# A change to a kernel

A Trainium2 kernel in raw Bass. Each change is traced through the code before it is run; then its result is given, and at the end why.

## The inputs

From the reference program:

~~~python
D_MODEL = 1024
BATCH = 1
SEQ = 256
DEPTH = 4
N_MIXERS = 3
N_A = (DEPTH + 2) // 3
N_B = (DEPTH + 1) // 3
N_C = DEPTH // 3
BLOCK = 128
N_META = 16
PAD = BLOCK - N_META
NEG = -1e30
DEEPNORM_ALPHA = (2.0 * DEPTH) ** 0.25
DEEPNORM_BETA = (8.0 * DEPTH) ** -0.25
LN_EPS = 1e-5
RMS_EPS = 1e-6
FOX_HEADS = 16
FOX_HEAD_DIM = 64
FOX_GATE_BIAS = 4.0
SWA_Q_HEADS = 16
SWA_KV_HEADS = 2
SWA_HEAD_DIM = 64
WINDOW = 128
ROPE_THETA = 500000.0
ROPE_DIM = SWA_HEAD_DIM // 4
MLA_HEADS = 16
MLA_Q_LORA = 384
MLA_KV_LORA = 256
MLA_NOPE = 64
MLA_ROPE = 32
MLA_V = 64
MLA_ROPE_THETA = 10000.0
D_FF = 2816
CONV_W = 3
kernel_name = "hybrid_fox_swa_mla_convffn_trunk"
~~~

The reference program's inputs, by name, type and shape:

~~~text
x: float32 [1, 256, 1024]
meta_tokens: float32 [16, 1024]
ln1_g: float32 [4, 1024]
ln1_b: float32 [4, 1024]
ln2_g: float32 [4, 1024]
ln2_b: float32 [4, 1024]
fox_w_in: float32 [2, 1024, 3088]
fox_b_f: float32 [2, 16]
fox_w_o: float32 [2, 1024, 1024]
swa_w_in: float32 [1, 1024, 1280]
swa_sinks: float32 [1, 16]
swa_w_o: float32 [1, 1024, 1024]
mla_w_a: float32 [1, 1024, 672]
mla_g_q: float32 [1, 384]
mla_g_kv: float32 [1, 256]
mla_w_uq: float32 [1, 384, 1536]
mla_w_ukv: float32 [1, 256, 2048]
mla_w_o: float32 [1, 1024, 1024]
ffn_w_in: float32 [4, 1024, 5632]
ffn_conv_w: float32 [4, 3, 5632]
ffn_conv_b: float32 [4, 5632]
ffn_w_out: float32 [4, 2816, 1024]
~~~

## The kernel

This version passes the check below. Parts that the changes do not touch are left out, as marked.

~~~python
from contextlib import ExitStack
import numpy as np
import concourse.bass as bass
from concourse import mybir
F32 = mybir.dt.float32
F32R = mybir.dt.float32r
ALU = mybir.AluOpType
ACT = mybir.ActivationFunctionType
P = 128
D = 1024
DC = D // P
SEQ = 256
N_META = 16
T = SEQ + N_META
DEPTH = 4
ALPHA = (2.0 * DEPTH) ** 0.25
# ... lines 17 to 19 left out
HEADS = 16
# ... lines 21 to 24 left out
D_FF = 2816
FC = D_FF // P
FA = 13
SPLIT = (FA + 1) // 2
# ... lines 29 to 34 stand in the diff
SCOL = (0, 16, 160, 432)
SW = SCOL[3]
PCOL = (0, P, 3 * P)
# ... lines 38 to 43 left out
class Stage:
    def __init__(self, name, panels, units, body=None):
        self.name, self.panels, self.units = name, panels, units
        self.body = body or len(panels)
        self.turns = len(panels) // self.body
        self.body_units = units // self.turns
    def new_units(self, j):
        before = {u for p in self.panels[:j] for u, _, _ in p}
        return sorted({u for u, _, _ in self.panels[j]} - before)
def whole(name, n, body=None):
    return Stage(name, [[(j, k, k) for k in range(DC)] for j in range(n)], n, body)
# ... lines 55 to 57 left out
DOWN_TILES = (8, 7, 7)
def down(name):
    one = [(u, t, sum(DOWN_TILES[:u]) + t) for u in range(3) for t in range(DOWN_TILES[u])]
# ... lines 61 to 67 stand in the diff
FFN = [whole("up", 2 * FC, 4), down("down")]
def plan():
    u = p = 0
# ... lines 71 to 79 left out
LAYERS, N_UNITS, N_PANELS = plan()
ROPES = [sum({"fox": 0, "swa": 1 + 8, "mla": 1 + 4}[k] for k in KINDS[:a + 1]) for a in range(DEPTH)]
def const_columns():
    at, n = {}, 0
# ... lines 84 to 90 left out
        at[name] = (n, n + width)
# ... lines 92 to 94 left out
def build_program(nc, x, weights, consts, out):
    with ExitStack() as ctx:
        def sb(name, shape, dt=F32):
            return ctx.enter_context(nc.sbuf_tensor(name, shape, dt))
        def sem(name):
            return ctx.enter_context(nc.semaphore(name))
        h = sb("h", [P, DC, T])
        h_hi = sb("h_hi", [P, DC, T], F32R)
        h_lo = sb("h_lo", [P, DC, T], F32R)
# ... lines 104 to 108 left out
        q_all = sb("q_all", [P, DC, T])
        q_rope = sb("q_rope", [P, 4, T])
        v_tok = sb("v_tok", [P, 3, D])
        raw = [sb(f"raw{s}", [P, UNIT]) for s in range(RING)]
        w_hi = [sb(f"w_hi{s}", [P, UNIT], F32R) for s in range(RING)]
        w_lo = [sb(f"w_lo{s}", [P, UNIT], F32R) for s in range(RING)]
# ... lines 115 to 121 left out
        sink_exp = sb("sink_exp", [P, 2, 3])
        rinv = sb("rinv", [P, 2, 3])
        y = sb("y", [P, 4, T])
        gated = sb("gated", [P, T])
# ... lines 126 to 137 stand in the diff
        gate_w = c("gate_w").rearrange("p (n k m) -> p n k m", n=2, k=DC)
        x_view = x.rearrange("k p t -> p k t")
        raw_landed = [sem(f"raw_landed{s}") for s in range(RING)]
        x_landed, const_landed, out_stored = sem("x_landed"), sem("const_landed"), sem("out_stored")
# ... lines 142 to 151 stand in the diff
        o_hi, o_split = sem("o_hi"), sem("o_split")
        v_turned, v_copied = sem("v_turned"), sem("v_copied")
        ones_row, decay_moved = sem("ones_row"), sem("decay_moved")
        gate_done, gate_act, decay_done = sem("gate_done"), sem("gate_act"), sem("decay_done")
        swapped, roped = sem("swapped"), sem("roped")
        lat_sq, lat_sum, lat_std, lat_scaled, lat_hi, lat_ready = (
            sem(n) for n in ("lat_sq", "lat_sum", "lat_std", "lat_scaled", "lat_hi", "lat_ready"))
        conv_begun, silu_done, gate_mul, hid_hi_done, hid_ready = (
            sem(n) for n in ("conv_begun", "silu_done", "gate_mul", "hid_hi_done", "hid_ready"))
        dve_own, act_own, pool_own = sem("dve_own"), sem("act_own"), sem("pool_own")
        class Own:
# ... lines 163 to 165 left out
            def turn(self, i, per, first=0):
                if not self.looping:
                    self.base += self.k
                self.i, self.per, self.k, self.looping = i, per, 0, True
                self.off = self.base - first * per
            def turned(self, turns):
                assert self.k == self.per, (self.k, self.per)
                self.base += turns * self.per
                self.k, self.looping = 0, False
            def link(self, ins):
                ins.then_inc(self.s, 1)
                self.k += 1
                value = self.i * self.per + (self.off + self.k) if self.looping else self.base + self.k
                self.eng.wait_ge(self.s, value)
        def bank(p):
            return ps[:, p % BANKS, 0:T]
        def at(buf, i):
            return buf[:, i, :] if isinstance(i, int) else \
                buf[:, bass.ds(i, 1), :].rearrange("p o t -> p (o t)")
# ... lines 185 to 189 left out
        def turns(eng, n, emit, first=0):
            if n - first == 1:
                emit(first)
            elif n > first:
                with eng.Fori(first, n) as i:
                    emit(i)
        block = ctx.enter_context(nc.Block())
        @block.sync
        def _(sp):
            sp.dma_start(h[:], x_view).then_inc(x_landed, 16)
            sp.dma_start(raw[0][:], weights[0]).then_inc(raw_landed[0], 16)
            sp.dma_start(cst[:], consts).then_inc(const_landed, 16)
            for u in range(1, RING):
                sp.dma_start(raw[u][:], weights[u]).then_inc(raw_landed[u], 16)
            def unit(u, s):
                sp.wait_ge(lo_ready, u - (RING - 1))
                src = weights[u] if isinstance(u, int) else weights[bass.ds(u, 1)].rearrange("a p n -> p (a n)")
                sp.dma_start(raw[s][:], src).then_inc(raw_landed[s], 16)
            full = N_UNITS // RING
            with sp.Fori(1, full) as i:
                for s in range(RING):
                    unit(i * RING + s, s)
# ... lines 212 to 218 stand in the diff
        def _(pe):
            def panel(s, u0, p0, i, j, rhs, ready=None):
                pn = i * s.body + (p0 + j)
                b = bank(p0 + j)
                if not (isinstance(pn, int) and pn < BANKS):
                    pe.wait_ge(bank_free, pn - (BANKS - 1))
                tiles = s.panels[j]
                new = set(s.new_units(j))
                for n, (u, t, k) in enumerate(tiles):
                    un = i * s.body_units + (u0 + u)
                    first = u in new
# ... lines 230 to 236 stand in the diff
                    xhi, xlo = rhs(k)
                    m = pe.matmul(b, whi, xhi, start=n == 0, stop=False)
                    if first and not (isinstance(un, int) and un == 0):
                        m.then_inc(w_used, 1)
# ... lines 241 to 256 stand in the diff
                return h_hi[:, k, :], h_lo[:, k, :]
            def from_first(k):
                return hid_hi[:, k, :], hid_lo[:, k, :]
            def from_latent(first):
                return lambda k: (hid_hi[:, LAT + first + k, :], hid_lo[:, LAT + first + k, :])
            def from_hidden(k):
                return hidden(0, k), hidden(1, k)
            def norm_ready(n):
                return lambda k: pe.wait_ge(h_ready, 8 * n + k + 1)
            n_v = [0]
            def turn_values(layer, n, stage):
                s, _, p0 = LAYERS[layer][stage]
                pe.wait_ge(bank_free, p0 + len(s.panels))
                for m in range(n):
                    b = ps[:, 4 + m % 2]
                    if m >= 2:
                        pe.wait_ge(v_copied, n_v[0] + m - 1)
                    for ch in (2, 0, 1):
                        a, e = ch * P, min(T, (ch + 1) * P)
                        t = pe.transpose(b[0:e - a, ch * P:(ch + 1) * P], q_all[:, m, a:e], ident)
                    t.then_inc(v_turned, 1)
                n_v[0] += n
            def attention(a, kind):
                rows = K_ROWS[kind]
                h0 = HEADS * a
                def step(i, j, scoring=True, turning=True, mixing=True):
# ... lines 283 to 298 left out
                    if turning:
# ... lines 300 to 304 left out
                        def turn(col, ch, key, keys_n=P):
                            q = CHUNKS[ch][1] - CHUNKS[ch][0]
                            c0 = PCOL[ch] + key
                            return pe.transpose(b[0:keys_n, col:col + q], pr[0:q, c0:c0 + keys_n], ident[0:q, 0:q])
# ... lines 309 to 325 left out
                    step(0, j, turning=j >= 3, mixing=False)
                with pe.Fori(1, 4) as i:
                    for j in range(4):
# ... lines 329 to 351 stand in the diff
                    m.then_inc(gate_done, 1)
                    gemm(a, "k", from_h)
                    pe.wait_ge(decay_moved, 16 * (n_fox + 1))
                    pe.wait_ge(ones_row, n_fox + 1)
# ... lines 356 to 382 stand in the diff
                    n_swap[0] += 1
                    for k in range(5):
                        pe.wait_ge(lat_sq, k + 1)
                        pe.matmul(ps[:, 5 if k < 3 else 6, 0:T], ones, y[:, k % 4, :],
# ... lines 387 to 389 left out
                    turn_values(a, 8, "v")
                    pe.wait_ge(v_copied, n_v[0])
# ... lines 392 to 402 stand in the diff
                pe.wait_ge(bank_free, LAYERS[a]["o"][2])
                if ROPES[a]:
# ... lines 405 to 416 stand in the diff
            def split_hi(u):
                u, slot, rounds = u
                act.wait_ge(raw_landed[slot], rounds * 16)
                if not (isinstance(u, int) and u < RING):
                    act.wait_ge(w_used, u - (RING - 1))
                act.activation(w_hi[slot][:], raw[slot][:], ACT.Copy).then_inc(hi_ready, 1)
            def units_of(layer, name, i, j):
                s, u0, _ = LAYERS[layer][name]
                for u in s.new_units(j):
                    first = u0 + u + AHEAD
# ... lines 427 to 431 left out
            def gemm(layer, name, evac=None, links=0, straight=False):
                s, _, p0 = LAYERS[layer][name]
                def turn(i):
                    own.turn(i, links)
                    for j in range(s.body):
                        for u in units_of(layer, name, i, j):
                            split_hi(u)
                        if evac is not None:
                            evac(i, j, i * s.body + (p0 + j))
                if straight:
                    for i in range(s.turns):
                        turn(i)
                else:
                    turns(act, s.turns, turn)
                own.turned(s.turns)
# ... lines 447 to 455 left out
            def attention(a, kind):
                h0 = HEADS * a
                def step(i, j, exping=True, copying=True, outputs=True):
# ... lines 459 to 468 left out
                    if exping:
# ... lines 470 to 477 left out
                        for ch, (lo, hi) in enumerate(CHUNKS):
                            r = hi - lo
                            ins = act.activation(probs[0:r, j, PCOL[ch]:PCOL[ch] + hi],
                                                 scores[0:r, s, SCOL[ch]:SCOL[ch + 1]], ACT.Exp,
                                                 bias=stats[0:r, s, 1, ch:ch + 1],
                                                 accum_out=stats[0:r, s, 2, ch:ch + 1])
                        ins.then_inc(exped, 1)
                    if outputs and j % 2 == 1:
                        act.wait_ge(mixed, hn + (h0 - 3))
                        act.activation(at(hid_hi, i * 2 + (j - 5) // 2), ps[:, 6 + ((j - 5) // 2) % 2, 0:T],
                                       ACT.Copy).then_inc(o_hi, 1)
                for j in range(4):
                    step(0, j, copying=j >= 3, outputs=False)
                first = 1
                if a == 0:
                    for j in range(4):
                        step(1, j)
                    first = 2
                with act.Fori(first, 4) as i:
                    for j in range(4):
# ... lines 498 to 516 stand in the diff
            for u in range(AHEAD):
                split_hi((u, u, 1))
            act.wait_ge(const_landed, 16)
            act.wait_ge(init_done, 8)
# ... lines 521 to 527 stand in the diff
                    act.wait_ge(gate_done, n_fox + 1)
                    gb = CONST["gate_b"][0] + n_fox
                    bias = cst[0:16, gb:gb + 1]
                    act.activation(z, ps[0:16, 6, 0:T], ACT.Identity, bias=bias)
                    own.link(act.activation(mag, ps[0:16, 6, 0:T], ACT.Abs, bias=bias))
                    own.link(act.activation(e, mag, ACT.Exp, scale=-1.0))
                    own.link(act.activation(u1, e, ACT.Identity, bias=1.0))
                    act.activation(lnu, u1, ACT.Ln).then_inc(gate_act, 1)
# ... lines 536 to 544 stand in the diff
                    pa = LAYERS[a]["a"][2]
                    act.wait_ge(bank_free, pa + 5)
                    for k in range(5):
                        if k >= 4:
                            act.wait_ge(lat_sum, k - 3)
                        act.activation(y[:, k % 4, :], q_all[:, k, :], ACT.Square).then_inc(lat_sq, 1)
                    for k, (width, at_sum) in enumerate(((Q_LORA, 3), (KV_LORA, 5))):
                        act.wait_ge(lat_sum, at_sum)
                        act.activation(squares[:, k, :], ps[:, 5 + k, 0:T], ACT.Sqrt, scale=float(D) / width,
                                       bias=eps[:, 1:2]).then_inc(lat_std, 1)
                    g0 = CONST["rms_g"][0]
                    for k in range(5):
                        act.wait_ge(lat_scaled, k + 1)
                        act.activation(hid_hi[:, LAT + k, :], q_all[:, k, :], ACT.Identity,
                                       scale=cst[:, g0 + k:g0 + k + 1]).then_inc(lat_hi, 1)
                    gemm(a, "v")
                    copy_values(8)
                    gemm(a, "q")
# ... lines 563 to 570 stand in the diff
                    act.activation(y[:, 2 * slot, :], y[:, 2 * slot, :], ACT.Silu).then_inc(silu_done, 1)
                def hidden_hi(k, dst):
                    act.wait_ge(gate_mul, k + 1)
                    act.activation(dst, gated[:], ACT.Copy).then_inc(hid_hi_done, 1)
                def up_turn(least):
                    def turn(i):
                        for j in range(4):
                            if least or j >= 2:
                                k = i * 2 + (FC * a + j // 2 - 1)
                                if j % 2 == 0:
                                    silu(k, (j // 2 + 1) % 2)
                                else:
                                    hidden_hi(k, hidden(0, (i * 2 + (j // 2 - 1), least + j // 2 - 1)))
                            for u in units_of(a, "up", i, j):
                                split_hi(u)
                            idx = i * 4 + j
                            par = conv_par[:, a]
                            col = (lambda w: par[:, idx, w:w + 1]) if isinstance(idx, int) else \
                                (lambda w: par[:, bass.ds(idx, 1), w])
                            act.wait_ge(panel_done, i * 4 + (pu + j + 1))
                            act.activation(y[:, j, :], bank(pu + j), ACT.Identity,
                                           scale=col(2), bias=col(3)).then_inc(conv_begun, 1)
                    return turn
                turns(act, 1, up_turn(0))
                turns(act, SPLIT, up_turn(2), first=1)
# ... lines 596 to 603 stand in the diff
            pool.memset(eps[:, 0:1], LN_EPS).then_inc(init_done, 1)
            pool.memset(eps[:, 1:2], RMS_EPS).then_inc(init_done, 1)
            pool.memset(scales[:, 0:1], SCALE["fox"]).then_inc(init_done, 1)
            pool.memset(scales[:, 1:2], SCALE["mla"]).then_inc(init_done, 1)
            for buf, value in ((stats, 1.0), (v_tok, 0.0), (probs, 0.0), (v_pair, 0.0)):
# ... lines 609 to 629 stand in the diff
                scale = scales[:, n:n + 1].broadcast_to([P, T])
                def step(i, j, queries=True, values=True):
                    hn = i * 4 + j
                    looping = not isinstance(hn, int)
                    if queries:
# ... lines 635 to 641 left out
                        ins = pool.tensor_tensor(q_aug[0:64, s, :], src, scale[r:r + 64], ALU.mult)
                        if kind == "mla":
                            src = at(q_rope, i)[32 * j:32 * j + 32]
                            own.link(ins)
                            ins = pool.tensor_tensor(q_aug[64:96, s, :], src, scale[32 * j:32 * j + 32], ALU.mult)
# ... lines 647 to 673 left out
            for a, kind in enumerate(KINDS):
# ... lines 675 to 696 left out
                def gate_turn(least):
                    def turn(i):
                        for n in range(2):
                            if least or n:
                                k = (i * 2 + (n - 1), least + n - 1)
                                gate(i * 2 + (FC * a + n - 1), (n + 1) % 2, hidden(0, k), hidden(1, k))
# ... lines 703 to 709 left out
        def _(dve):
            own = Own(dve, dve_own)
            copy = dve.tensor_copy
            def tt(out_, a_, b_, op):
                return dve.tensor_tensor(out_, a_, b_, op)
            def split_lo(u, slot):
                dve.wait_ge(hi_ready, u + 1)
                tt(w_lo[slot][:], raw[slot][:], w_hi[slot][:].bitcast(F32), ALU.subtract).then_inc(lo_ready, 1)
            def split_units(layer, name, i, j):
                s, u0, _ = LAYERS[layer][name]
                for u in s.new_units(j):
                    first = u0 + u + AHEAD
# ... lines 722 to 733 stand in the diff
                    for i in range(s.turns):
# ... lines 735 to 741 stand in the diff
                return evac
            def to_keys(body):
                def evac(i, j, b, pn):
                    m2 = i * (2 * body) + 2 * j
                    copy(keys_at(m2), b[0:64])
                    copy(keys_at(m2 + 1), b[64:128]).then_inc(bank_free, 1)
# ... lines 748 to 750 left out
            def rope(qn, swap_no, cos, sin, dst, rows=P):
                tt(y[0:rows, 0, :], qn[0:rows], cos[0:rows], ALU.mult)
                dve.wait_ge(swapped, swap_no)
                own.link(tt(y[0:rows, 1, :], ps[0:rows, 7, 0:T], sin[0:rows], ALU.mult))
                return tt(dst, y[0:rows, 0, :], y[0:rows, 1, :], ALU.add)
            def attention(a, kind):
                h0, p0 = HEADS * a, HEADS // 2 * a
                mask = c("mask_window" if kind == "swa" else "mask_causal")
                def step(i, j, masking=True, norming=True, splitting=True):
# ... lines 760 to 791 left out
                    if splitting and j % 2 == 1:
                        pair = i * 2 + (j - 5) // 2
                        dve.wait_ge(o_hi, pair + (p0 + 1))
                        tt(at(hid_lo, pair), ps[:, 6 + ((j - 5) // 2) % 2, 0:T],
                           at(hid_hi, pair).bitcast(F32), ALU.subtract).then_inc(o_split, 1)
                for j in range(4):
                    step(0, j, norming=j >= 1, splitting=False)
                with dve.Fori(1, 4) as i:
                    own.turn(i, 8 if kind == "swa" else 4, first=1)
                    for j in range(4):
                        step(i, j)
# ... lines 803 to 829 stand in the diff
            for u in range(AHEAD):
                split_lo(u, u)
# ... lines 832 to 834 left out
            for a, kind in enumerate(KINDS):
                if kind == "fox":
# ... lines 837 to 854 left out
                    own.link(tt(lnu, lnu, z, ALU.add))
                    own.link(dve.tensor_scalar(zero, zero, 0.0, 1.0, ALU.mult, ALU.add))
                    dve.tensor_tensor_scan(mag, zero, lnu, 0.0, ALU.mult, ALU.add).then_inc(decay_done, 1)
                    gemm(a, "k", to_keys(4))
# ... lines 859 to 886 stand in the diff
                    gemm(a, "a", to_q(6))
                    n_swap += 1
                    pa = LAYERS[a]["a"][2]
                    dve.wait_ge(bank_free, pa + 6)
                    own.link(tt(scores[0:32, 0, 0:T], q_all[0:32, 5, :], cos[0:32], ALU.mult))
                    dve.wait_ge(swapped, n_swap)
                    own.link(tt(scores[0:32, 1, 0:T], ps[0:32, 7, 0:T], sin[0:32], ALU.mult))
                    own.link(tt(scores[0:32, 0, 0:T], scores[0:32, 0, 0:T], scores[0:32, 1, 0:T], ALU.add))
                    copy(keys[64:96, :, :], scores[0:32, 0, 0:T].unsqueeze(1).broadcast_to([32, HEADS, T])).then_inc(roped, 1)
                    g0 = CONST["rms_g"][0]
                    for k in range(5):
# ... lines 898 to 902 left out
                        tt(q_all[:, k, :], q_all[:, k, :], buf, ALU.mult).then_inc(lat_scaled, 1)
                        dve.wait_ge(lat_hi, k + 1)
                        dve.scalar_tensor_tensor(hid_lo[:, LAT + k, :], q_all[:, k, :], cst[:, g0 + k:g0 + k + 1],
                                                 hid_hi[:, LAT + k, :].bitcast(F32), ALU.mult,
                                                 ALU.subtract).then_inc(lat_ready, 1)
                    gemm(a, "v", to_q(8))
                    n_v += 8
# ... lines 910 to 927 stand in the diff
                    col = (lambda w: par[:, idx, w:w + 1]) if isinstance(idx, int) else \
                        (lambda w: par[:, bass.ds(idx, 1), w])
                    yj = y[:, j, :]
                    dve.wait_ge(conv_begun, i * 4 + (2 * FC * a + j + 1))
                    own.link(dve.scalar_tensor_tensor(yj[:, 1:T], b[:, 0:T - 1], col(1), yj[:, 1:T],
                                                      ALU.mult, ALU.add))
# ... lines 934 to 941 stand in the diff
def units(w, per_unit=1):
    a = panels(w)
# ... lines 944 to 976 left out
    up = units(inp["ffn_w_in"][a])
    up = np.stack([up[:FC], up[FC:]], 1).reshape(2 * FC, P, UNIT)
# ... lines 979 to 982 left out
    cos, sin = np.ones((P, T), np.float32), np.zeros((P, T), np.float32)
    perm = np.zeros((P, P), np.float32)
# ... lines 985 to 993 left out
    both = []
# ... lines 995 to 1010 left out
        cos, sin, perm = rope_tables(*args)
# ... lines 1012 to 1027 left out
def kernel(**inputs):
# ... lines 1029 to 1039 left out
    args = [nc.dram_tensor(n, a.shape, mybir.dt.from_np(a.dtype), kind="ExternalInput").ap()
# ... lines 1041 to 1045 left out
~~~

## The check

Each version is built for the chip and then run in the instruction-level simulator with its race detector on. The run must end, and the outputs must be finite and agree with the reference within bounds. A version can fail by a data race, a semaphore race, a deadlock, NaN or inf, wrong values, a read of memory that it has not written, or a refusal by the build. The simulator fills memory that was never written with NaN and refuses most reads of bytes that still belong to an earlier tile.

## Change 1, to the kernel above

~~~diff
--- before.py
+++ after.py
@@ -29,6 +29,7 @@
 LAT = 8
 UNIT = 8 * P
 RING = 4
+CENTER_DVE = 5
 AHEAD = RING - 1
 BANKS = 4
 CHUNKS = ((0, N_META), (N_META, N_META + P), (N_META + P, T))
@@ -61,7 +62,7 @@
     return Stage(name, [[(3 * j + u, t, k) for u, t, k in one] for j in range(DC)], 3 * DC, 4)
 MIXER = {
     "fox": [whole("v", 8, 4), whole("q", 8, 4), whole("k", 8, 4), whole("o", 8, 4)],
-    "swa": [whole("v", 1), whole("k", 1), whole("q", 8, 4), whole("o", 8, 4)],
+    "swa": [whole("vk", 2), whole("q", 8, 4), whole("o", 8, 4)],
     "mla": [whole("a", 6), parts("v", 8, 2, 4), parts("q", 8, 3, 2), parts("r", 4, 3, 2),
             parts("k", 8, 2, 4), whole("o", 8, 4)],
 }
@@ -126,12 +127,13 @@
         squares = sb("squares", [P, 2, T])
         total = sb("total", [P, T])
         rstd = sb("rstd", [P, T])
-        eps = sb("eps", [P, 2])
+        eps = sb("eps", [P, 3])
         scales = sb("scales", [P, 2])
         ps = ctx.enter_context(nc.psum_tensor("ps", [P, 8, 512], F32))
         def c(name, rows=P):
             a, b = CONST[name]
             return cst[0:rows, a:b]
+        shift, total_sq, mean_sq, mean = (y[:, i, :] for i in range(4))
         ident, ones = c("ident"), c("ones")
         ln_par = c("ln").rearrange("p (n two k) -> p n two k", two=2, k=DC)
         conv_par = c("conv").rearrange("p (l j w) -> p l j w", l=DEPTH, w=4)
@@ -142,10 +144,12 @@
         hi_ready, lo_ready, w_used = sem("hi_ready"), sem("lo_ready"), sem("w_used")
         panel_done, bank_free = sem("panel_done"), sem("bank_free")
         init_done = sem("init_done")
-        resid_added, mu_done, centered = sem("resid_added"), sem("mu_done"), sem("centered")
-        squared, square_used, std_done = sem("squared"), sem("square_used"), sem("std_done")
-        rescaled, norm_hi, affine_done = sem("rescaled"), sem("norm_hi"), sem("affine_done")
-        h_ready = sem("h_ready")
+        shift_sum, shift_ready, shifted = sem("shift_sum"), sem("shift_ready"), sem("shifted")
+        mean_done, mean_squared, mean_copied = sem("mean_done"), sem("mean_squared"), sem("mean_copied")
+        sq_mean_done, var_done, std_done = sem("sq_mean_done"), sem("var_done"), sem("std_done")
+        total_added, sq_added, centered = sem("total_added"), sem("sq_added"), sem("centered")
+        squared, rescaled, norm_hi = sem("squared"), sem("rescaled"), sem("norm_hi")
+        affine_done, h_ready, out_ready = sem("affine_done"), sem("h_ready"), sem("out_ready")
         staged, scored, masked, negated = sem("staged"), sem("scored"), sem("masked"), sem("negated")
         exped, normed, transposed = sem("exped"), sem("normed"), sem("transposed")
         pt_copied, v_staged, mixed = sem("pt_copied"), sem("v_staged"), sem("mixed")
@@ -212,7 +216,7 @@
             for u in range(full * RING, N_UNITS):
                 unit(u, u % RING)
             for chunk in range(DC):
-                sp.wait_ge(affine_done, 8 * (2 * DEPTH - 1) + chunk + 1)
+                sp.wait_ge(out_ready, chunk + 1)
                 sp.dma_start(out[chunk], h[:, chunk, N_META:T]).then_inc(out_stored, 16)
             sp.wait_ge(out_stored, 16 * DC)
         @block.tensor
@@ -230,7 +234,7 @@
                     if first:
                         pe.wait_ge(lo_ready, un + 1)
                         new.discard(u)
-                    if ready is not None and j == 0:
+                    if ready is not None and j == 0 and isinstance(i, int) and i == 0:
                         ready(k)
                     slot = (u0 + u) % RING
                     whi, wlo = w_hi[slot][:, t * P:(t + 1) * P], w_lo[slot][:, t * P:(t + 1) * P]
@@ -241,16 +245,41 @@
                     pe.matmul(b, whi, xlo, start=False, stop=False)
                     m = pe.matmul(b, wlo, xhi, start=False, stop=n == len(tiles) - 1)
                 m.then_inc(panel_done, 1)
-            def gemm(layer, name, rhs, ready=None, after=None, straight=False):
+            def leading_panels(s, u0, p0, rhs, ready, count):
+                for k in range(DC):
+                    ready(k)
+                    for j in range(count):
+                        b, slot = bank(p0 + j), (u0 + j) % RING
+                        if k == 0:
+                            if p0 + j >= BANKS:
+                                pe.wait_ge(bank_free, p0 + j - (BANKS - 1))
+                            pe.wait_ge(lo_ready, u0 + j + 1)
+                        whi, wlo = w_hi[slot][:, k * P:(k + 1) * P], w_lo[slot][:, k * P:(k + 1) * P]
+                        xhi, xlo = rhs(k)
+                        m = pe.matmul(b, whi, xhi, start=k == 0, stop=False)
+                        if (k == 0 and j == 0 and u0) or (k == DC - 1 and j):
+                            m.then_inc(w_used, 1)
+                        pe.matmul(b, whi, xlo, start=False, stop=False)
+                        m = pe.matmul(b, wlo, xhi, start=False, stop=k == DC - 1)
+                        if k == DC - 1:
+                            m.then_inc(panel_done, 1)
+            def gemm(layer, name, rhs, ready=None, after=None, lead=0, straight=False):
                 s, u0, p0 = LAYERS[layer][name]
                 def turn(i):
                     for j in range(s.body):
-                        panel(s, u0, p0, i, j, rhs, ready)
+                        if isinstance(i, int) and i == 0 and j < lead:
+                            if j == 0:
+                                leading_panels(s, u0, p0, rhs, ready, lead)
+                        else:
+                            panel(s, u0, p0, i, j, rhs, ready)
                         if after is not None:
                             after(i, j)
                 if straight:
                     for i in range(s.turns):
                         turn(i)
+                elif lead:
+                    turn(0)
+                    turns(pe, s.turns, turn, first=1)
                 else:
                     turns(pe, s.turns, turn)
             def from_h(k):
@@ -329,23 +358,34 @@
                         step(i, j)
                 for j in range(4):
                     step(4, j, scoring=False, turning=j < 3)
-            def norm(n):
-                pe.wait_ge(resid_added, 8 * n + 8)
-                pe.matmul(ps[:, 5, 0:T], ones, total[:], start=True, stop=True).then_inc(mu_done, 1)
-                for k in range(DC):
-                    pe.wait_ge(squared, 8 * n + k + 1)
-                    pe.matmul(ps[:, 6, 0:T], ones, squares[:, k % 2, :], start=k == 0,
-                              stop=k == DC - 1).then_inc(square_used, 1)
+            def output(n, stage, rhs, ready=None):
+                p0 = LAYERS[n // 2][stage][2]
+                def after(i, j):
+                    if (i, j) == (0, 1):
+                        pe.wait_ge(bank_free, p0 + 1)
+                        pe.matmul(ps[:, 5, 0:T], ones, h[:, 0, :], start=True, stop=True).then_inc(shift_sum, 1)
+                gemm(n // 2, stage, rhs, ready, after, straight=True)
+                pe.wait_ge(shift_ready, n + 1)
+                pe.wait_ge(total_added, 6 * (n + 1))
+                pe.matmul(ps[:, 5, 0:T], ones, total[:], start=True, stop=False)
+                pe.wait_ge(sq_added, 6 * (n + 1))
+                pe.matmul(ps[:, 6, 0:T], ones, total_sq, start=True, stop=False)
+                pe.wait_ge(bank_free, p0 + 8)
+                pe.matmul(ps[:, 5, 0:T], ones, h[:, 7, :], start=False, stop=True).then_inc(mean_done, 1)
+                pe.wait_ge(squared, 8 * n + 8)
+                pe.matmul(ps[:, 6, 0:T], ones, squares[:, 1, :], start=False, stop=True).then_inc(sq_mean_done, 1)
             n_swap = [0]
             n_fox = 0
             pe.wait_ge(const_landed, 16)
             for a, kind in enumerate(KINDS):
                 nr = norm_ready(2 * a)
                 if kind == "fox":
-                    gemm(a, "v", from_h, nr, straight=a == 0)
+                    gemm(a, "v", from_h, nr, lead=3)
                     turn_values(a, 8, "v")
                     pe.wait_ge(v_copied, n_v[0])
                     gemm(a, "q", from_h)
+                    if a:
+                        pe.wait_ge(affine_done, 8 * 2 * a)
                     for k in range(DC):
                         m = pe.matmul(ps[0:16, 6, 0:T], gate_w[:, n_fox, k, :], h[:, k, :],
                                       start=k == 0, stop=k == DC - 1)
@@ -356,27 +396,30 @@
                     n_fox += 1
                 elif kind == "swa":
                     perm = c("perm_swa")
-                    gemm(a, "v", from_h, nr)
-                    turn_values(a, 1, "v")
+                    gemm(a, "vk", from_h, nr, lead=2)
+                    turn_values(a, 1, "vk")
                     def swap(src, done):
                         pe.wait_ge(bank_free, done)
                         pe.wait_ge(roped, n_swap[0])
                         pe.matmul(ps[:, 7, 0:T], perm, src, start=True, stop=True).then_inc(swapped, 1)
                         n_swap[0] += 1
-                    gemm(a, "k", from_h)
-                    swap(q_rope[:, 0, :], LAYERS[a]["k"][2] + 1)
+                    swap(q_rope[:, 0, :], LAYERS[a]["vk"][2] + 2)
                     base = n_swap[0]
                     pq = LAYERS[a]["q"][2]
+                    def swap_q(i, j):
+                        pe.wait_ge(bank_free, i * 4 + (pq + j))
+                        pe.wait_ge(roped, i * 4 + (base + j - 1))
+                        pe.matmul(ps[:, 7, 0:T], perm, at(q_all, i * 4 + (j - 1)),
+                                  start=True, stop=True).then_inc(swapped, 1)
                     def after(i, j):
-                        pe.wait_ge(bank_free, i * 4 + (pq + j + 1))
-                        pe.wait_ge(roped, i * 4 + (base + j))
-                        pe.matmul(ps[:, 7, 0:T], perm, at(q_all, i * 4 + j),
-                                  start=True, stop=True).then_inc(swapped, 1)
-                    gemm(a, "q", from_h, after=after)
+                        if i or j:
+                            swap_q(i, j)
+                    gemm(a, "q", from_h, after=after, straight=True)
+                    swap_q(1, 4)
                     n_swap[0] += 8
                 else:
                     perm = c("perm_mla")
-                    gemm(a, "a", from_h, nr)
+                    gemm(a, "a", from_h, nr, lead=3)
                     pe.wait_ge(bank_free, LAYERS[a]["a"][2] + 6)
                     pe.wait_ge(roped, n_swap[0])
                     pe.matmul(ps[:, 7, 0:T], perm, q_all[:, 5, :], start=True, stop=True).then_inc(swapped, 1)
@@ -392,11 +435,15 @@
                     gemm(a, "q", from_latent(0))
                     pr = LAYERS[a]["r"][2]
                     base = n_swap[0]
-                    def after(i, j):
+                    def swap_r(j):
                         pe.wait_ge(bank_free, pr + j + 1)
                         pe.wait_ge(roped, base + j)
                         pe.matmul(ps[:, 7, 0:T], perm, q_rope[:, j, :], start=True, stop=True).then_inc(swapped, 1)
+                    def after(i, j):
+                        if j:
+                            swap_r(j - 1)
                     gemm(a, "r", from_latent(0), after=after)
+                    swap_r(3)
                     n_swap[0] += 4
                     gemm(a, "k", from_latent(3))
                 pe.wait_ge(v_copied, n_v[0])
@@ -405,12 +452,9 @@
                     pe.wait_ge(roped, ROPES[a])
                 attention(a, kind)
                 pe.wait_ge(o_split, 8 * (a + 1))
-                gemm(a, "o", from_first)
-                norm(2 * a)
-                gemm(a, "up", from_h, norm_ready(2 * a + 1))
-                gemm(a, "down", from_hidden, ready=lambda k: pe.wait_ge(hid_ready, FC * a + k + 1),
-                     straight=a == DEPTH - 1)
-                norm(2 * a + 1)
+                output(2 * a, "o", from_first)
+                gemm(a, "up", from_h, norm_ready(2 * a + 1), lead=3)
+                output(2 * a + 1, "down", from_hidden, lambda k: pe.wait_ge(hid_ready, FC * a + k + 1))
         @block.scalar
         def _(act):
             own = Own(act, act_own)
@@ -498,19 +542,42 @@
                         step(i, j)
                 for j in range(4):
                     step(4, j, exping=False, copying=j < 3)
-            def norm(n):
+            def square(n, k):
+                p0 = LAYERS[n // 2]["down" if n % 2 else "o"][2]
+                act.wait_ge(bank_free, p0 + k + 1)
+                if k == 0:
+                    act.wait_ge(shifted, n + 1)
+                if k >= 2:
+                    act.wait_ge(sq_added, 6 * n + max(1, k - 2))
+                elif n and k == 1:
+                    act.wait_ge(sq_mean_done, n)
+                act.activation(squares[:, k % 2, :], h[:, k, :], ACT.Square).then_inc(squared, 1)
+            def output(n, stage):
+                def after(i, j, pn):
+                    k = i * 4 + j
+                    if k == 1:
+                        act.wait_ge(shift_sum, n + 1)
+                        act.activation(shift, ps[:, 5, 0:T], ACT.Copy, scale=float(DC)).then_inc(shift_ready, 1)
+                    if k == 2:
+                        square(n, 0)
+                    if k >= 2:
+                        square(n, k - 1)
+                gemm(n // 2, stage, after, straight=True)
+                act.activation(eps[:, 2:3], eps[:, 0:1], ACT.Sqrt)
+                square(n, 7)
+                act.wait_ge(mean_done, n + 1)
+                act.activation(mean_sq, ps[:, 5, 0:T], ACT.Square).then_inc(mean_squared, 1)
+                act.activation(mean, ps[:, 5, 0:T], ACT.Copy).then_inc(mean_copied, 1)
+                act.wait_ge(var_done, n + 1)
+                act.activation(rstd[:], rstd[:], ACT.Sqrt, bias=eps[:, 0:1]).then_inc(std_done, 1)
+                last = n == 2 * DEPTH - 1
                 for k in range(DC):
-                    act.wait_ge(centered, 8 * n + k + 1)
-                    if n or k >= 2:
-                        act.wait_ge(square_used, 8 * n + k - 1)
-                    act.activation(squares[:, k % 2, :], h[:, k, :], ACT.Square).then_inc(squared, 1)
-                act.wait_ge(square_used, 8 * n + 8)
-                act.activation(rstd[:], ps[:, 6, 0:T], ACT.Sqrt, bias=eps[:, 0:1]).then_inc(std_done, 1)
-                last = n == 2 * DEPTH - 1
-                for k in range(DC if not last else 0):
                     act.wait_ge(rescaled, 8 * n + k + 1)
-                    act.activation(h_hi[:, k, :], h[:, k, :], ACT.Identity, scale=ln_par[:, n, 0, k:k + 1],
-                                   bias=ln_par[:, n, 1, k:k + 1]).then_inc(norm_hi, 1)
+                    beta = ln_par[:, n, 1, k:k + 1]
+                    if last:
+                        act.activation(h[:, k, :], h[:, k, :], ACT.Identity, bias=beta).then_inc(out_ready, 1)
+                    else:
+                        act.activation(h_hi[:, k, :], h[:, k, :], ACT.Identity, bias=beta).then_inc(norm_hi, 1)
             act.wait_ge(x_landed, 16)
             for k in range(DC):
                 act.activation(h_hi[:, k, :], h[:, k, :], ACT.Copy).then_inc(norm_hi, 1)
@@ -521,7 +588,7 @@
             n_fox = 0
             for a, kind in enumerate(KINDS):
                 if kind == "fox":
-                    gemm(a, "v", straight=a == 0)
+                    gemm(a, "v")
                     copy_values(8)
                     gemm(a, "q")
                     z, mag, e, u1, lnu = (y[0:16, 0, :], y[0:16, 1, :], y[0:16, 2, :], y[0:16, 3, :], gated[0:16, :])
@@ -536,9 +603,8 @@
                     gemm(a, "k")
                     n_fox += 1
                 elif kind == "swa":
-                    gemm(a, "v")
+                    gemm(a, "vk")
                     copy_values(1)
-                    gemm(a, "k")
                     gemm(a, "q")
                 else:
                     gemm(a, "a")
@@ -563,8 +629,7 @@
                     gemm(a, "r")
                     gemm(a, "k")
                 attention(a, kind)
-                gemm(a, "o")
-                norm(2 * a)
+                output(2 * a, "o")
                 pu = LAYERS[a]["up"][2]
                 def silu(k, slot):
                     act.wait_ge(bank_free, k * 2 + (pu + 1 - 2 * FC * a))
@@ -596,8 +661,7 @@
                 turns(act, FC // 2, up_turn(2 * SPLIT), first=SPLIT)
                 silu(FC * a + FC - 1, 1)
                 hidden_hi(FC * a + FC - 1, hidden(0, FC - 1))
-                gemm(a, "down", straight=a == DEPTH - 1)
-                norm(2 * a + 1)
+                output(2 * a + 1, "down")
         @block.gpsimd
         def _(pool):
             own = Own(pool, pool_own)
@@ -609,21 +673,30 @@
                 pool.memset(buf[:], value).then_inc(init_done, 1)
             def norm(n, stage):
                 _, _, p0 = LAYERS[n // 2][stage]
-                if n:
-                    pool.wait_ge(mu_done, n)
-                own.link(pool.memset(total[:], 0.0))
-                for k in range(DC):
+                for k in range(1, DC - 1):
                     pool.wait_ge(bank_free, p0 + k + 1)
-                    pool.tensor_tensor(total[:], total[:], h[:, k, :], ALU.add).then_inc(resid_added, 1)
-                    pool.wait_ge(resid_added, 8 * n + k + 1)
-                last = n == 2 * DEPTH - 1
-                for k in range(DC):
-                    if last:
-                        pool.wait_ge(rescaled, 8 * n + k + 1)
+                    if k == 1:
+                        pool.wait_ge(shifted, n + 1)
+                        if n:
+                            pool.wait_ge(sq_mean_done, n)
                     else:
-                        pool.wait_ge(norm_hi, 8 * (n + 1) + k + 1)
-                    pool.tensor_scalar(h[:, k, :], h[:, k, :], ln_par[:, n, 0, k:k + 1],
-                                       ln_par[:, n, 1, k:k + 1], ALU.mult, ALU.add).then_inc(affine_done, 1)
+                        pool.wait_ge(total_added, 6 * n + k - 1)
+                    pool.tensor_tensor(total[:], h[:, 0, :] if k == 1 else total[:], h[:, k, :],
+                                       ALU.add).then_inc(total_added, 1)
+                    pool.wait_ge(squared, 8 * n + k + 1)
+                    if k > 1:
+                        pool.wait_ge(sq_added, 6 * n + k - 1)
+                    pool.tensor_tensor(total_sq, squares[:, 0, :] if k == 1 else total_sq, squares[:, k % 2, :],
+                                       ALU.add).then_inc(sq_added, 1)
+                pool.wait_ge(mean_copied, n + 1)
+                pool.wait_ge(squared, 8 * n + 8)
+                for k in range(CENTER_DVE, DC):
+                    pool.tensor_tensor(h[:, k, :], h[:, k, :], mean, ALU.subtract).then_inc(centered, 1)
+                if n < 2 * DEPTH - 1:
+                    for k in range(DC):
+                        pool.wait_ge(h_ready, 8 * (n + 1) + k + 1)
+                        pool.tensor_scalar(h[:, k, :], h[:, k, :], ln_par[:, n, 1, k:k + 1], None,
+                                           ALU.add).then_inc(affine_done, 1)
             def attention(a, kind):
                 h0 = HEADS * a
                 n = 1 if kind == "mla" else 0
@@ -722,12 +795,15 @@
                     if isinstance(i, int) and i * s.body_units + first >= N_UNITS:
                         continue
                     split_lo(i * s.body_units + first, first % RING)
-            def gemm(layer, name, evac, links=0, straight=False):
+            def gemm(layer, name, evac, links=0, before=None, straight=False):
                 s, _, p0 = LAYERS[layer][name]
                 def turn(i):
-                    own.turn(i, links)
+                    if links is not None:
+                        own.turn(i, links)
                     for j in range(s.body):
                         split_units(layer, name, i, j)
+                        if before is not None:
+                            before(i, j)
                         dve.wait_ge(panel_done, i * s.body + (p0 + j + 1))
                         evac(i, j, bank(p0 + j), i * s.body + (p0 + j))
                 if straight:
@@ -735,7 +811,8 @@
                         turn(i)
                 else:
                     turns(dve, s.turns, turn)
-                own.turned(s.turns)
+                if links is not None:
+                    own.turned(s.turns)
             def to_q(body):
                 def evac(i, j, b, pn):
                     copy(at(q_all, i * body + j), b).then_inc(bank_free, 1)
@@ -803,27 +880,49 @@
                 own.turned(3)
                 for j in range(4):
                     step(4, j, masking=False, norming=j < 1)
-            def residual(i, j, b, pn, body=4):
-                hk = at(h, i * body + j)
-                dve.scalar_tensor_tensor(hk, hk, ALPHA, b, ALU.mult, ALU.add).then_inc(bank_free, 1)
-            def norm(n):
+            def output(n, stage):
+                def before(i, j):
+                    k = i * 4 + j
+                    if k == 0 and n:
+                        dve.wait_ge(affine_done, 8 * n)
+                    if k == 1:
+                        dve.wait_ge(shift_ready, n + 1)
+                        tt(h[:, 0, :], h[:, 0, :], shift, ALU.subtract).then_inc(shifted, 1)
+                    if k:
+                        own.link(dve.scalar_tensor_tensor(h[:, k, :], h[:, k, :], ALPHA, shift,
+                                                          ALU.mult, ALU.subtract))
+                def join(i, j, b, pn):
+                    k = i * 4 + j
+                    if k:
+                        tt(h[:, k, :], h[:, k, :], b, ALU.add).then_inc(bank_free, 1)
+                    else:
+                        dve.scalar_tensor_tensor(h[:, 0, :], h[:, 0, :], ALPHA, b,
+                                                 ALU.mult, ALU.add).then_inc(bank_free, 1)
+                gemm(n // 2, stage, join, links=None, before=before, straight=True)
                 last = n == 2 * DEPTH - 1
-                dve.wait_ge(mu_done, n + 1)
-                for k in range(DC):
-                    tt(h[:, k, :], h[:, k, :], ps[:, 5, 0:T], ALU.subtract).then_inc(centered, 1)
+                dve.wait_ge(mean_done, n + 1)
+                dve.wait_ge(squared, 8 * n + CENTER_DVE)
+                for k in range(CENTER_DVE):
+                    tt(h[:, k, :], h[:, k, :], ps[:, 5, 0:T], ALU.subtract)
+                    if k == 1:
+                        dve.wait_ge(mean_squared, n + 1)
+                        dve.wait_ge(sq_mean_done, n + 1)
+                        tt(rstd[:], ps[:, 6, 0:T], mean_sq, ALU.subtract).then_inc(var_done, 1)
                 dve.wait_ge(std_done, n + 1)
                 own.link(dve.reciprocal(rstd[:], rstd[:]))
                 def lo_part(k):
-                    dve.wait_ge(affine_done, 8 * n + k + 1)
-                    tt(h_lo[:, k, :], h[:, k, :], h_hi[:, k, :].bitcast(F32), ALU.subtract).then_inc(h_ready, 1)
+                    dve.wait_ge(norm_hi, 8 * (n + 1) + k + 1)
+                    dve.scalar_tensor_tensor(h_lo[:, k, :], h[:, k, :], ln_par[:, n, 1, k:k + 1],
+                                             h_hi[:, k, :].bitcast(F32), ALU.add, ALU.subtract).then_inc(h_ready, 1)
                 for k in range(DC):
-                    dve.wait_ge(squared, 8 * n + k + 1)
-                    tt(h[:, k, :], h[:, k, :], rstd[:], ALU.mult).then_inc(rescaled, 1)
-                    if k >= 3 and not last:
-                        lo_part(k - 3)
+                    if k >= CENTER_DVE:
+                        dve.wait_ge(centered, (DC - CENTER_DVE) * n + k - CENTER_DVE + 1)
+                    dve.scalar_tensor_tensor(h[:, k, :], h[:, k, :], ln_par[:, n, 0, k:k + 1], rstd[:],
+                                             ALU.mult, ALU.mult).then_inc(rescaled, 1)
+                    if k and not last:
+                        lo_part(k - 1)
                 if not last:
-                    for k in range(DC - 3, DC):
-                        lo_part(k)
+                    lo_part(DC - 1)
             for k in range(DC):
                 dve.wait_ge(norm_hi, k + 1)
                 tt(h_lo[:, k, :], h[:, k, :], h_hi[:, k, :].bitcast(F32), ALU.subtract).then_inc(h_ready, 1)
@@ -859,28 +958,29 @@
                     n_fox += 1
                 elif kind == "swa":
                     cos, sin = c("cos_swa"), c("sin_swa")
-                    gemm(a, "v", to_q(1))
                     n_v += 1
-                    def k_evac(i, j, b, pn):
-                        copy(q_rope[:, 0, :], b).then_inc(bank_free, 1)
-                        dve.wait_ge(bank_free, pn + 1)
-                    gemm(a, "k", k_evac)
+                    def vk_evac(i, j, b, pn):
+                        copy((q_all if j == 0 else q_rope)[:, 0, :], b).then_inc(bank_free, 1)
+                    gemm(a, "vk", vk_evac)
+                    dve.wait_ge(bank_free, LAYERS[a]["vk"][2] + 2)
                     n_swap += 1
                     own.link(rope(q_rope[:, 0, :], n_swap, cos, sin, q_rope[:, 0, :]))
                     copy(keys[0:64, 0, :], q_rope[0:64, 0, :])
                     copy(keys[0:64, 1, :], q_rope[64:128, 0, :]).then_inc(roped, 1)
                     dve.wait_ge(v_turned, n_v)
                     base = n_swap
+                    def rope_q(m):
+                        dve.wait_ge(roped, base + m)
+                        qn = q_all[:, m, :]
+                        rope(qn, base + m + 1, cos, sin, qn).then_inc(roped, 1)
                     def q_evac(i, j, b, pn):
-                        qn = at(q_all, i * 4 + j)
-                        copy(qn, b).then_inc(bank_free, 1)
+                        m = i * 4 + j
+                        copy(q_all[:, m, :], b).then_inc(bank_free, 1)
                         dve.wait_ge(bank_free, pn + 1)
-                        if isinstance(i, int):
-                            dve.wait_ge(roped, base + i * 4 + j)
-                        else:
-                            dve.wait_ge(roped, i * 4 + (base + j))
-                        rope(qn, i * 4 + (base + j + 1), cos, sin, qn).then_inc(roped, 1)
-                    gemm(a, "q", q_evac, links=4)
+                        if m:
+                            rope_q(m - 1)
+                    gemm(a, "q", q_evac, links=None, straight=True)
+                    rope_q(7)
                     n_swap += 8
                 else:
                     cos, sin = c("cos_mla"), c("sin_mla")
@@ -910,18 +1010,21 @@
                     dve.wait_ge(v_turned, n_v)
                     gemm(a, "q", to_q(8))
                     base = n_swap
+                    def rope_r(m):
+                        dve.wait_ge(roped, base + m)
+                        qn = q_rope[:, m, :]
+                        rope(qn, base + m + 1, cos, sin, qn).then_inc(roped, 1)
                     def r_evac(i, j, b, pn):
-                        qn = q_rope[:, j, :]
-                        copy(qn, b).then_inc(bank_free, 1)
+                        copy(q_rope[:, j, :], b).then_inc(bank_free, 1)
                         dve.wait_ge(bank_free, pn + 1)
-                        dve.wait_ge(roped, base + j)
-                        rope(qn, base + j + 1, cos, sin, qn).then_inc(roped, 1)
-                    gemm(a, "r", r_evac, links=4)
+                        if j:
+                            rope_r(j - 1)
+                    gemm(a, "r", r_evac, links=None)
+                    rope_r(3)
                     n_swap += 4
                     gemm(a, "k", to_keys(8))
                 attention(a, kind)
-                gemm(a, "o", residual)
-                norm(2 * a)
+                output(2 * a, "o")
                 def conv(i, j, b, pn):
                     idx = i * 4 + j
                     par = conv_par[:, a]
@@ -934,8 +1037,7 @@
                     dve.scalar_tensor_tensor(yj[:, 2:T], b[:, 0:T - 2], col(0), yj[:, 2:T],
                                              ALU.mult, ALU.add).then_inc(bank_free, 1)
                 gemm(a, "up", conv, links=4)
-                gemm(a, "down", residual, straight=a == DEPTH - 1)
-                norm(2 * a + 1)
+                output(2 * a + 1, "down")
 def panels(w):
     k, n = w.shape
     return w.reshape(k // P, P, n // P, P).transpose(2, 1, 0, 3)
~~~

### Trace

1. The hunks in order.
- Constants: `CENTER_DVE = 5`. The swa "v" and "k" stages become one stage "vk" of 2 panels.
- Buffers: `eps` gets a third column; `shift, total_sq, mean_sq, mean` become views of `y` slots 0–3.
- Semaphores: the norm set is replaced by 18 names.
- sync: stores wait on `out_ready`.
- PE: `leading_panels` and `lead`; `output` replaces `norm`, using PSUM banks 5 and 6; the swa and mla swaps move one panel later.
- ACT: `square` and `output`; beta only in the normalised write.
- Pool: `total`, `total_sq`, centering of chunks 5–7, beta add.
- DVE: `output` with `before` and `join`; ropes one panel later; `links=None`.

2. `leading_panels`, weight ring. Could `w_used` release a slot early? For "up", unit u0 signals at k=0, j=0, so the count is u0 and unit u0-1 is finished. Unit u0+1 signals only at k=7, j=1, after the last matmul of j=0; u0+2 signals at k=7, j=2. ACT's `split_hi` of u0+4 (slot of u0) waits for u0+1. MATMULs complete in program order by the Trainium skill's TensorE page, so the slot is finished with. With u0=0 no first increment is made, matching `un == 0` in `panel`. Panel 3 then brings the count to u0+3.

3. Does the lead starve? It needs at most units u0..u0+2, split AHEAD=3 units earlier during the previous stage or, with u0=0, by the `range(AHEAD)` loops before the first stage. ACT's panel 0 splits u0+3 against `w_used` ≥ u0, which fires at k=0. Banks p0..p0+2 wait for `bank_free` counts p0-3..p0-1. For vk, `turns(..., first=1)` with one turn emits nothing. "up" has 11 turns: `turn(0)`, then the loop 1..10, where `isinstance(i, int)` disables the ready waits. No cycle forms.

4. `output`, k=0 and 1. DVE writes h0 and increments `bank_free` to p0+1. PE, after panel 1, waits for it and writes bank 5. ACT waits `shift_sum`, writes y0, and increments `shift_ready`. DVE's k=1 waits on that before `tt(h[:, 0, :], ..., shift)`. The h0 read-after-write is therefore closed through PE and ACT. Scale 8 turns a sum over 1024 into the mean of chunk 0, if `ones` holds 1/1024, as the old norm implied. PE's panel 1 needs only units split at panel 0 or earlier, in "o" and in "down" (3 units per panel), so nothing waits in a ring.

5. k≥1: `ALPHA*h - shift` goes through `own.link`, then adds the bank. With `links=None` the link counts as base+k, and the next `own.turn` folds k into base. The same holds for "r" (one turn) and "q" (straight), so the assertion in `turned` is not met with a wrong count.

6. `squares` slots. Square 2 overwrites slot 0, read by Pool's k=1: `max(1, 0)=1` covers it. Square 3 needs count 1, square 4 needs 2, square 7 needs 5; each names the reader of that slot. Among the norms' own reads, slot 0 was last read at the next n by Pool k=6; PE waits `sq_added` 6(n+1) before `mean_done`, which ACT has passed. Slot 1 waits `sq_mean_done` n. Pool makes 6 increments per n for k=1..6.

7. Sums. `total` holds h0..h6, and PE adds h7 after `bank_free` p0+8. `total_sq` holds squares 0..6, and PE adds `squares[:, 1, :]` after `squared` 8n+8. Pool's next overwrite of `total` waits `sq_mean_done` n. Both products are complete.

8. Is `y` still live from up when ACT writes y0 in down? Panel 0 of down waits `hid_ready` for k up to 21, so all gates and convolutions precede `bank_free` p0+1. `mean` (y3) is rewritten by up only after `panel_done`, which follows `h_ready`, `rescaled` and `centered`.

9. Centering and rescale. DVE waits `squared` 8n+5 before touching chunks 0..4; Pool waits `squared` 8n+8 and `mean_copied` for 5..7. `centered` reaches 3n+k-4 for k=5..7. The reciprocal's link comes after the DVE subtractions on a FIFO engine. `h_hi` takes h+beta, `h_lo` takes (h+beta)-h_hi, and Pool adds beta only after `h_ready`. The next DVE k=0 waits `affine_done` 8n, and the fox gate waits 8·2a. The last norm stores after `out_ready`.

10. swa swaps. At m=1, PE waits `bank_free` pq+1 and `roped` base, swapping chunk 0; at m=7, pq+7 and base+6; `swap_q(1, 4)` gives pq+8, base+7, chunk 7. DVE copies panel m, then ropes m-1 waiting `swapped` base+m. Bank 7 is overwritten only after the previous rope's `roped`. mla's `swap_r` follows the same counts, ending with chunk 3.

11. Bank 5 after `mean_done`: who reads it? DVE runs `tt(h[:, k, :], h[:, k, :], ps[:, 5, 0:T], ...)` for k=0..4. ACT, released by the same increment, runs `Square` and then `Copy` of `ps[:, 5, 0:T]`. DVE waits `mean_squared` only after k=1, and nothing orders `Copy` against k=2..4. The Trainium skill's PSUM page counts ACT and DVE reads of one bank and quadrant as a collision on the chip, reads against reads included. As memory accesses the bytes are unchanged by both, so values do not depend on the order. Whether the simulator's detector reports a pair with no write is not shown by any printed line.

12. Other PSUM. Bank 6 is read by DVE after `sq_mean_done`, with `mean_sq` in SBUF as the only other input, so there is one PSUM input. Pool touches no PSUM. The shift in bank 5 is overwritten by PE only after `shift_ready`.

13. Left-out lines: host packing, `plan` and part of Pool cannot be checked for the "vk" name. `eps` grows by 4 bytes, and the semaphore count stays below the 256 on the core, of which some are reserved, on the printed lines.

14. Weighing: every write-involving order, count and value traced closes. The riskiest new access is the paired bank 5 read of step 11. No line orders it, but both sides only read, after `mean_done` has closed PE's write. The forecast is a pass, with a PSUM bank conflict as the main alternative.

Verdict before the run: it passes the check (chance of passing: 62 in 100).

### Result

The version failed with a data race.

~~~text
PsumBankConflict: PSUM bank conflict (core 0): DVE READ(ps) and the earlier Activation READ(ps) both use PSUM bank 5, partitions 0-31, and nothing orders them: the earlier instruction is Activation instruction #164 and engine DVE is only synchronized with Activation instructions through #160.
Prior Instruction I-7292 : ACT Activation out=[dt.float32@y_set+816:[[1088, 128], [1, 272]]] in=[dt.float32@ps_set+2560:[[4096, 128], [1, 272]], 0, 1, 0] func=ActivationFunctionType.Copy  update:S[mean_copied]++1
Current Instruction I-12060 : DVE TensorTensor wait:S[squared]>=5 out=[dt.float32@h_set:[[2176, 128], [1, 272]]] in=[dt.float32@h_set:[[2176, 128], [1, 272]], dt.float32@ps_set+2560:[[4096, 128], [1, 272]]] op=AluOpType.subtract 
~~~

## Trying a fix

Step 11 found this. The Activation `Copy` that updates `mean_copied` is I-7292, #164; DVE's I-12060, waiting `squared`>=5, is the k=0 subtraction, synchronized only through #160. DVE must wait for `mean_copied`, which also covers the preceding `Square` and PE's write.

~~~diff
--- before.py
+++ after.py
@@ -901,5 +901,5 @@
                 gemm(n // 2, stage, join, links=None, before=before, straight=True)
                 last = n == 2 * DEPTH - 1
-                dve.wait_ge(mean_done, n + 1)
+                dve.wait_ge(mean_copied, n + 1)
                 dve.wait_ge(squared, 8 * n + CENTER_DVE)
                 for k in range(CENTER_DVE):
~~~

Every DVE subtraction from bank 5 now follows both Activation reads, and `Copy` itself follows PE's last write. No cycle forms, because `Square` and `Copy` need only `mean_done`; Activation waits for `var_done` afterwards. The count n + 1 matches one `mean_copied` increment per norm. Bank 6 has DVE as its only norm reader. The remaining risk is a later fault in the moved ropes, the leading panels or left-out lines that this early stop hid. Chance of passing: 80 in 100.

The patched version passed the check.

The pass confirms that `dve.wait_ge(mean_copied, n + 1)` orders the pair and that no second fault was hidden in this check; the patched version was not run on a chip. It is a cure: DVE's centering now follows both ACT reads. It gives up the overlap of that centering with them, and with `square(n, 7)`, which ACT issues ahead of them and which `mean_done` did not require. DVE's later wait on `mean_squared` is now redundant, since ACT issues `Square` before `Copy`.

## Why change 1 failed

The deciding rule is in the message and on the Trainium skill's PSUM page: two engines may not use one bank and quadrant unordered, reads included. Before the change only DVE read bank 5 in the norm, while ACT squared `h` from SBUF and read bank 6. A chip would be harmed if the reads overlapped: the page measured ScalarE-read with VectorE-read raising `PSUM_COLLISION`, mostly with wrong data. This kernel on a chip: not run.

The trace in hindsight. Step 11 found the pair and the rule, "reads against reads included", then set it aside with "values do not depend on the order". That is false on the chip when the reads overlap: the same page says colliding readers mostly get wrong data. It also left open whether the detector reports a pair without a write, which the message now answers; step 14 forecast a pass on that gap.

Step 11 was also too narrow in naming k=2..4. `dve.wait_ge(mean_squared, n + 1)` stands after the k=1 subtraction, so k=0 and k=1 were unordered against Square and Copy alike. The patched version moves the order ahead of all five subtractions.

To carry over. When a change gives a PSUM bank a second reading engine, find the semaphore that orders the two engines' reads of the same bank and quadrant, since one producer's semaphore that releases both leaves the reads unordered against each other, and the check reports that even with no write.
